# A change to a kernel

A Trainium2 kernel in raw Bass. Each change is traced through the code before it is run; then its result is given, and at the end why.

## The inputs

From the reference program:

~~~python
D_MODEL = 1024
BATCH = 1
SEQ = 512
DEPTH = 2
CHUNK = 64
D_FF = 2816
FFN_RES = 0.5
D_CONV = D_MODEL // 2
CONV_A_WIDTH = 31
N_HEADS_B = 8
HEAD_DIM = 64
D_ATTN = N_HEADS_B * HEAD_DIM
Q_BLOCK = 128
CONV_C_WIDTH = 3
D_SHORT = D_MODEL
N_EVEN = (DEPTH + 1) // 2
N_ODD = DEPTH // 2
D_IN_EVEN = 2 * D_CONV + 3 * D_ATTN + N_HEADS_B
D_IN_ODD = 3 * D_SHORT
EPS = 1e-6
kernel_name = "hybrid_conformer_fox_shortconv_trunk"
_drawn_inputs = setup_inputs
def setup_inputs(seed: int = 0) -> dict:
    key = jax.random.key(seed)
    ks = iter(jax.random.split(key, 32))
    f32 = jnp.float32
    def nrm(shape, fan_in):
        return jax.random.normal(next(ks), shape, f32) * (fan_in ** -0.5)
    def gain(shape):
        return 1.0 + 0.02 * jax.random.normal(next(ks), shape, f32)
    return {
        "x": jax.random.normal(next(ks), (BATCH, SEQ, D_MODEL), f32),
        "ffn1_norm": gain((DEPTH, D_MODEL)),
        "ffn1_w_gate": nrm((DEPTH, D_MODEL, D_FF), D_MODEL),
        "ffn1_w_up": nrm((DEPTH, D_MODEL, D_FF), D_MODEL),
        "ffn1_w_down": nrm((DEPTH, D_FF, D_MODEL), D_FF),
        "mix_norm": gain((DEPTH, D_MODEL)),
        "ffn2_norm": gain((DEPTH, D_MODEL)),
        "ffn2_w_gate": nrm((DEPTH, D_MODEL, D_FF), D_MODEL),
        "ffn2_w_up": nrm((DEPTH, D_MODEL, D_FF), D_MODEL),
        "ffn2_w_down": nrm((DEPTH, D_FF, D_MODEL), D_FF),
        "ev_w_in": nrm((N_EVEN, D_MODEL, D_IN_EVEN), D_MODEL),
        "ev_b_f": jax.random.uniform(next(ks), (N_EVEN, N_HEADS_B), f32, 1.0, 5.0),
        "ev_conv_w": nrm((N_EVEN, CONV_A_WIDTH, D_CONV), CONV_A_WIDTH),
        "ev_conv_b": 0.01 * jax.random.normal(next(ks), (N_EVEN, D_CONV), f32),
        "ev_conv_norm": gain((N_EVEN, D_CONV)),
        "ev_q_norm": gain((N_EVEN, HEAD_DIM)),
        "ev_k_norm": gain((N_EVEN, HEAD_DIM)),
        "ev_w_out": nrm((N_EVEN, D_CONV + D_ATTN, D_MODEL), D_CONV + D_ATTN),
        "od_w_in": nrm((N_ODD, D_MODEL, D_IN_ODD), D_MODEL),
        "od_conv_w": nrm((N_ODD, CONV_C_WIDTH, D_SHORT), CONV_C_WIDTH),
        "od_w_out": nrm((N_ODD, D_SHORT, D_MODEL), D_SHORT),
    }
def setup_inputs(seed=0):
    import zlib
    import numpy as np
    out = dict(_drawn_inputs(seed))
    spreads = {}
    factors = {'ffn1_norm': 3.495,
     'ffn2_norm': 4.824,
     'ev_conv_b': 5.274,
     'ev_conv_norm': 4.657,
     'ev_q_norm': 8.0,
     'ev_k_norm': 8.0}
    for name, (base, spread) in spreads.items():
        noise = np.random.default_rng([zlib.crc32(name.encode()), seed]).standard_normal(out[name].shape)
        drawn = base * np.exp(spread * noise) if base else spread * noise
        out[name] = __import__('jax').numpy.asarray(drawn.astype(out[name].dtype))
    for name, factor in factors.items():
        out[name] = (out[name] * factor).astype(out[name].dtype)
    return out
~~~

## The kernel

This version passes the check below. Parts that the changes do not touch are left out, as marked.

~~~python
import math
from contextlib import ExitStack
import concourse.bass as bass
from concourse import mybir
P = 128
BANKS = 8
EPS = 1e-6
MASKED = -1.0e30
LOG_EXP = "natural_log_exp_and_others"
class Phase:
    def __init__(self, kind, units, row_tiles, **more):
        self.kind, self.units, self.row_tiles = kind, units, row_tiles
# ... lines 13 to 20 left out
def plan(phases):
    unit = pair = gate_act = h = 0
    for n, ph in enumerate(phases):
        ph.unit0, ph.pair0, ph.act0, ph.h0, ph.pair_end = unit, pair, gate_act, h, pair
# ... lines 25 to 31 left out
        if n:
            phases[n - 1].next = ph
    return phases
def trunk(nc, t_in, out):
# ... lines 36 to 38 left out
    _, S, D = x_in.shape
    FF = t_in["ffn1_w_gate"].shape[2]
    CONV = t_in["ev_conv_w"].shape[2]
# ... lines 42 to 45 left out
    ATT = HEADS * HD
    WARM, WARM_BLOCK = (2, 2, 6, 2), 2
    KD, KF, TB = D // P, FF // P, S // P
    CB, AB = CONV // P, ATT // P
    HALF = KF // 2
    QK = 2 * AB
# ... lines 52 to 60 left out
    phases = plan(
# ... lines 62 to 73 left out
    A_GATE, VP, A_OUT = phases[2], phases[4], phases[5]
    LAST = phases[-1]
# ... lines 76 to 85 left out
    ROW = 4 * S
# ... lines 87 to 100 left out
    SQ = room(2 * ROW)
    sq, sum_hi, sum_lo = at("sq", [P, 2, S], f32, SQ), at("sum_hi", [P, S], f32r, SQ), at("sum_lo", [P, S], f32r, SQ + ROW)
# ... lines 103 to 112 left out
    V_Q = V_OD + TAPS_C * KD
    NVEC = V_Q + 2
    vec = own("vec", [P, NVEC])
    conv_w = own("conv_w", [P, TAPS * CB])
    qk_gain = own("qk_gain", [P, 2])
    TILE_ROWS = 4
    head_sel = own("head_sel", [P, TILE_ROWS])
    fan_rows, low_rows = own("fan_rows", [P, P], f32r), own("low_rows", [P, 1])
    wf_raw = own("wf_raw", [P, KD, HEADS])
    b_f, lo_row = own("b_f", [P, 1]), own("lo_row", [P, 1])
    rstd_col = own("rstd_col", [P, TB])
    neg_max = own("neg_max", [P, HEADS * TB])
    row_sum, row_inv = own("row_sum", [P, HEADS * TB]), own("row_inv", [P, HEADS * TB])
    mean_sq, log_mean = at("mean_sq", [P, S], f32, GATE), at("log_mean", [P, S], f32, GATE + ROW)
# ... lines 127 to 132 stand in the diff
    q_n, k_n = at("q_n", [P, AB, S], f32, H), at("k_n", [P, AB, S], f32, H + 2 * AB * ROW)
    VAT = H + 4 * AB * ROW
    v = at("v", [P, TB, ATT], f32, VAT)
    wf_hi, wf_lo = at("wf_hi", [P, KD, P], f32r, VAT), at("wf_lo", [P, KD, P], f32r, VAT + KD * P * 4)
    CAT = VAT + 2 * TB * ATT * 4
    cat_hi, cat_lo = at("cat_hi", [P, KD, S], f32r, CAT), at("cat_lo", [P, KD, S], f32r, CAT + KD * ROW)
    conv = at("conv", [P, CB, S], f32, CAT)
    qk_raw = at("qk_raw", [P, QK, S], f32, CAT + KD * ROW)
    AIN = CAT + 2 * KD * ROW
    a_in = at("a_in", [P, CB, S], f32, AIN)
    assert AIN + CB * ROW <= H + 2 * KF * ROW
    a_mean, a_log, a_rough, a_corr = (at(name, [P, S], f32, AIN + n * ROW)
                                       for n, name in enumerate(("a_mean", "a_log", "a_rough", "a_corr")))
    a_act = [at(f"a_act{b}", [P, S], f32, off)
             for b, off in enumerate((SCALED, HID, AIN + 2 * ROW, AIN + 3 * ROW))]
    assert HID == SCALED + ROW
    NORM_AT = H + (AB + 2) * ROW
    h_rough = at("h_rough", [P, S], f32, NORM_AT)
    h_mean, h_log = (at(name, [P, S], f32, H + (2 * AB + 2 + n) * ROW) for n, name in enumerate(("h_mean", "h_log")))
    head_rows = [at(f"head_rows{n}", [P, S], f32r, H + (4 * AB - 2 + n) * ROW) for n in range(2)]
    lf = [at(f"lf{i}", [P, S], f32, H + (AB + i) * ROW) for i in range(4)]
# ... lines 154 to 156 left out
    qk_sq_at = [sq[:, 0, :], sq[:, 1, :]] + [
# ... lines 158 to 162 left out
    PT = [XG + sum(HALF_ROWS) * WIDE * 4 * par for par in range(2)]
    pt = [[at(f"pt{par}{c}", [P, HALF_ROWS[c], WIDE], f32, PT[par] + c * TB * WIDE * 4)
           for c in range(2)] for par in range(2)]
    NPR = 8
    PROBS_B = PT[1] + sum(HALF_ROWS) * WIDE * 4
    assert PROBS_B + NPR // 2 * ROW <= XG + 2 * KD * ROW
    probs_a, probs_b = (at(name, [P, NPR // 2, S], f32, off)
                        for name, off in (("probs_a", CAT + KD * ROW), ("probs_b", PROBS_B)))
    y_hi, y_lo = at("y_hi", [P, KD, S], f32r, H), at("y_lo", [P, KD, S], f32r, H + KD * ROW)
    c_in = at("c_in", [P, KD, S], f32, H + 2 * KD * ROW)
    c_out = at("c_out", [P, KD, S], f32, H + 3 * KD * ROW)
    fin = at("fin", [P, 2, S], f32, XG)
    out_rows = at("out_rows", [P, 2, TB, P], f32, XG + 2 * ROW)
    assert end[0] <= nc.sbuf_top, (end[0], nc.sbuf_top)
# ... lines 177 to 183 stand in the diff
    EARLY = sum(ACT_TAPS_A) - sum(ACT_TAPS_A) // TAPS - 1
    PROD_HOME, PROD_PAST = [], []
    for n in range(len(ACT_TILES) * (TAPS - 1)):
        homes = range(4 if n < EARLY else len(tap_prod))
        past = {h: max([m for m in range(n) if PROD_HOME[m] == h], default=-1) for h in homes}
        PROD_HOME.append(min(homes, key=lambda h: past[h]))
# ... lines 190 to 196 stand in the diff
    TILES = HEADS * TB
    PAIRS = TILES // 2
    CHUNKS = PAIRS // 2
    INV_AT, TURN_AT, PT_AT, PV_AT, OUT_AT = 1, 2, 3, 5, 8
    STEPS = TB * (AB - 1) + OUT_AT + 1
    LAST_IN_BANK = 7
    NEXT_SPLIT = (6, 10, 13, 14)
    def every(t, offset, period, count):
        n = (t - offset) // period
        return n if t >= offset and (t - offset) % period == 0 and n < count else None
    def tile_of(i):
        return 2 * (i // (2 * TB)) + i % 2, Q_ORDER[i // 2 % TB]
    def score_bank(i):
        return 4 + i if i < 2 else (i - 2) % 4
# ... lines 211 to 220 left out
    with ExitStack() as ctx:
        bank = [ctx.enter_context(nc.psum_tensor(f"bank{i}", [P, S], f32)) for i in range(BANKS)]
# ... lines 223 to 233 left out
        whi_ready, wlo_ready, unit_done = sem("whi_ready"), sem("wlo_ready"), sem("unit_done")
        x_turned = sem("x_turned")
        x_new, xhi_ready, xlo_ready = sem("x_new"), sem("xhi_ready"), sem("xlo_ready")
        sq_ready, sq_added, sq_cleared = sem("sq_ready"), sem("sq_added"), sem("sq_cleared")
# ... lines 238 to 278 left out
        def unit_view(ph, tensor, slot, at_=0):
# ... lines 280 to 286 left out
        def _(sp):
# ... lines 288 to 336 left out
            for i in range(len(x_arrived)):
# ... lines 338 to 340 left out
                if i == 0:
                    load(phases[0], 0, 0)
            for ph in phases:
                for u in range(4):
                    if ph is not phases[0] or u > 0:
                        load(ph, 0, u)
                if ph is phases[0]:
# ... lines 348 to 357 left out
        def _(pool):
# ... lines 359 to 380 left out
            def add_squares(norm):
# ... lines 382 to 385 left out
                with pool.Fori(0, KD // 2) as g:
                    for half in range(2):
                        pool.wait_ge(sq_ready, g * 2 + (KD * norm + half + 1))
                        pool.tensor_tensor(sq_sum[:, :], sq_sum[:, :], sq[:, half, :], ALU.add)\
                            .then_inc(sq_added, 1)
                        pool.wait_ge(sq_added, g * 2 + (KD * norm + half + 1))
# ... lines 392 to 409 left out
            def norm_squares(n):
                b = (0, 1, 3, 2)[n]
                if b in DVE_TILES:
                    pool.wait_ge(conv_done, DVE_TILES.index(b) + 1)
                else:
                    pool.wait_ge(tap_added, (TAPS - 1) * (ACT_TILES.index(b) + 1))
                if n >= 2:
                    pool.wait_ge(a_added, n - 1)
                pool.tensor_tensor(sq[:, n % 2, :], conv[:, b, :], conv[:, b, :], ALU.mult).then_inc(a_sq, 1)
                if n:
                    pool.wait_ge(a_sq, n + 1)
                    first = sq[:, 0, :] if n == 1 else sq_sum[:, :]
                    pool.tensor_tensor(sq_sum[:, :], first, sq[:, n % 2, :], ALU.add).then_inc(a_added, 1)
            def gates(ph):
# ... lines 424 to 436 left out
                if ph is A_GATE:
# ... lines 438 to 445 left out
            for ph in phases:
# ... lines 447 to 467 left out
                if ph is A_GATE:
# ... lines 469 to 478 left out
                if ph is A_GATE:
                    add_taps(ACT_TAPS_NEXT + sum(ACT_TAPS_QK))
                if ph is VP:
                    add_taps(sum(ACT_TAPS_V) - sum(ACT_TAPS_T.values()))
                    pool.wait_ge(ssq_done, 2)
                    for t in range(STEPS):
# ... lines 485 to 491 left out
                        if t in A_SQ:
                            norm_squares(A_SQ.index(t))
# ... lines 494 to 496 left out
                if ph.kind in ("resid", "out") and ph.next_norm is not None:
                    if ph is A_OUT:
# ... lines 499 to 501 left out
        def _(act):
            act.dma_start(first_rows[:, :], t_in["ffn1_norm"].rearrange("l (k p) -> (l k) p", p=P))\
                .then_inc(first_arrived, 16)
            def split_hi(ph, g, u):
                if u >= 4 and isinstance(g, int) and g == ph.groups - 1:
                    ph, g, u = ph.next, 0, u - 4
                    if ph is None:
                        return
                n = ph.row_tiles * P
                i = ph.unit0 + u if not isinstance(g, int) else ph.unit0 + u + 4 * g
                if isinstance(g, int):
                    act.wait_ge(w_arrived[u % 4], 16 * (i // 4 + 1))
                    if ph.kind == "out" and i - ph.unit0 >= 2:
                        act.wait_ge(unit_done, i - 3)
                    elif i >= 2:
                        act.wait_ge(unit_done, i - 1)
                else:
                    act.wait_ge(w_arrived[u % 4], g * 16 + 16 * (i // 4 + 1))
                    act.wait_ge(unit_done, g * 4 + (i - 1))
                c0 = split_place(ph, u)
                act.activation(w_hi[:, u % 2, c0:c0 + n], raw[:, u % 4, 0:n], ACT.Copy).then_inc(whi_ready, 1)
            def new_x(j, half, norm):
                act.wait_ge(x_new, j + (KD * norm + 1))
                if norm > SPLIT_NORM and isinstance(j, int) and j == 0:
                    act.wait_ge(ssq_done, norm)
                if not isinstance(j, int) or KD * norm + j >= 2:
                    act.wait_ge(sq_added, j + (KD * norm - 1))
                one = bass.ds(j, 1)
                act.activation(xg_hi[:, one, :], x[:, one, :], ACT.Copy, scale=vec[:, bass.ds(j + GAIN_COL[norm], 1)])\
                    .then_inc(xhi_ready, 1)
                act.activation(sq[:, half:half + 1, :], x[:, one, :], ACT.Square).then_inc(sq_ready, 1)
            def first_high(j):
# ... lines 534 to 544 stand in the diff
                act.wait_ge(ready, n)
                act.activation(out_log, mean, ACT.Ln).then_inc(log_ready, 1)
                act.wait_ge(log_ready, logs[0])
                act.activation(out_rough, out_log, ACT.Exp, scale=-0.5).then_inc(done, 1)
            def head_root(n):
                norm_root(qk_mean, n, h_mean[:, :], h_log[:, :], h_rough[:, :], head_rough)
                act.wait_ge(head_rough, n)
                act.activation(bank[4 + n][:, :], h_rough[:, :], ACT.Square).then_inc(qk_root, 1)
            def head_hi(n):
                act.wait_ge(head_full, n)
                act.activation(head_rows[n - 1][:, :], bank[4 + n][:, :], ACT.Copy).then_inc(head_high, 1)
            def pair(ph):
                def group(g):
                    first = isinstance(g, int) and g == 0
                    for u in range(4):
                        f, par = g * 2 + u // 2, u // 2
                        if not (first and u in (1, 2)):
                            split_hi(ph, g, u + 2)
                        if first and u == 1:
                            split_hi(ph, g, 4)
                        if ph is A_GATE and first and u == 3:
# ... lines 566 to 569 left out
                        if first and u == 0:
                            if ph.norm != 1:
                                split_hi(ph, g, 3)
                            act.preload_act_table_set(LOG_EXP)
                            norm_root(mean_ready, ph.norm + 1, mean_sq[:, :], log_mean[:, :], rough[:, :], root_ready)
                            if ph.norm == 1:
                                split_hi(ph, g, 3)
                        if ph is A_GATE and not first and u == 2:
                            conv_taps(1)
                        if u % 2 == 0 and ph.gate != "none":
                            func = ACT.Silu if ph.gate == "silu" else ACT.Sigmoid
                            act.wait_ge(gate_scaled, f + (ph.pair0 + 1))
                            if not first:
                                act.wait_ge(gate_ready, f + (ph.pair0 - 1))
                            act.activation(acted[:, par, :], gate[:, par, :], func).then_inc(gate_acted, 1)
                        if ph is A_GATE and not first:
                            conv_taps(ACT_TAPS_A[u] - (1 if u == 1 else 0))
# ... lines 587 to 590 left out
            def run_groups(ph, group):
                peeled = 2 if ph is LAST else 1
# ... lines 593 to 599 left out
            def resid(ph):
                per_tile = 2 if ph.row_tiles == HALF else 1
                def group(g):
                    for u in range(4):
                        split_hi(ph, g, u + 2)
                        if u % per_tile == per_tile - 1 and ph.next_norm is not None:
                            j = g * (4 // per_tile) + u // per_tile
                            new_x(j, (u // per_tile) % 2, ph.next_norm)
                        if ph is LAST and u % 2 == 1:
                            send(g * 2 + u // 2 - 1, 1 - u // 2)
                run_groups(ph, group)
                if ph is LAST:
# ... lines 612 to 614 left out
            def merge(ph):
                for g in range(ph.groups):
                    for u in range(4):
                        if 4 * g + u < ph.units - 4:
                            split_hi(ph, g, u + 4)
                        elif u >= 2:
                            split_hi(ph, g, u + 2)
                        if (g, u) in SILU_AT:
                            conv_silu(SILU_AT.index((g, u)))
# ... lines 624 to 641 left out
            def conv_taps(n):
                for m in range(act_taps[0], min(act_taps[0] + n, TAPS * len(ACT_TILES))):
                    b, shift = ACT_TILES[m // TAPS], m % TAPS
                    k = TAPS - 1 - shift
                    wk = conv_w[:, k * CB + b:k * CB + b + 1]
                    if shift == 0:
                        act.wait_ge(pair_out, A_GATE.pair0 + b + 1)
                        act.activation(conv[:, b, :], a_in[:, b, :], ACT.Identity, scale=wk,
                                       bias=vec[:, V_CB + b:V_CB + b + 1]).then_inc(tap_made, 1)
                        continue
                    p = m - m // TAPS - 1
                    if PROD_PAST[p] >= 0:
                        act.wait_ge(tap_added, PROD_PAST[p] + 1)
                    act.activation(tap_prod[PROD_HOME[p]][:, 0:S - shift], a_in[:, b, 0:S - shift], ACT.Copy,
                                   scale=wk).then_inc(tap_made, 1)
                act_taps[0] += n
# ... lines 658 to 663 left out
            def value(tb):
                act.wait_ge(v_done, tb + 1)
                act.activation(v[:, tb, :], bank[tb][:, :], ACT.Copy, scale=rstd_col[:, tb:tb + 1]).then_inc(v_even, 1)
            def attention(ph):
                for t in range(STEPS):
                    if t == 1:
                        act.wait_ge(col_ready, 1)
                        value(0)
                        conv_taps(ACT_TAPS_V[4])
                        value(2)
                    if t in NEXT_SPLIT:
                        n = NEXT_SPLIT.index(t)
                        if n < 2:
                            split_hi(ph, 0, 4 + n)
                        else:
                            split_hi(A_OUT, 0, n)
                    j = every(t, OUT_AT, TB, AB)
                    if j is not None:
# ... lines 682 to 684 left out
                    if copied is not None and copied < PAIRS:
# ... lines 686 to 692 left out
                                           bank[4 + par][:, 0:(qb + 1) * P].rearrange("p (k q) -> p k q", q=P),
                                           ACT.Copy).then_inc(pt_ready, 1)
                    if t < PAIRS:
                        for i in (2 * t, 2 * t + 1):
                            n = (tile_of(i)[1] + 1) * P
                            act.wait_ge(max_ready, i + 1)
                            if i >= NPR:
                                act.wait_ge(probs_turned, i - NPR + 1)
                            act.activation(probs(i, n), bank[score_bank(i)][:, 0:n], ACT.Exp, bias=neg_max[:, i:i + 1],
                                           accum_out=row_sum[:, i:i + 1]).then_inc(exp_done, 1)
                    if t == A_ROOT:
                        norm_root(am_ready, 1, a_mean[:, :], a_log[:, :], a_rough[:, :], ar_ready)
            act.wait_ge(consts_ready, 3)
            act.activation(ident_b[:, :], ident[:, :], ACT.Copy).then_inc(identr_ready, 1)
# ... lines 707 to 721 stand in the diff
                    pair(ph)
                elif ph.kind == "resid":
                    resid(ph)
                elif ph.kind == "out":
                    merge(ph)
                elif ph.kind == "single":
                    for i in range(ph.units):
                        split_hi(ph, i // 4, i % 4 + 2)
                        act.wait_ge(y_out, i + 1)
                        act.activation(y_hi[:, i, :], hid[:, :], ACT.Copy).then_inc(yhi_ready, 1)
                elif ph.kind == "qk":
                    act.wait_ge(sel_ready, 4)
                    act.activation(mask_b[:, :], mask[:, :], ACT.Copy).then_inc(identr_ready, 1)
                    act.wait_ge(vec_ready, 2)
# ... lines 736 to 739 left out
                    conv_taps(ACT_TAPS_NEXT)
                    for i in range(ph.units):
                        if i == AB + 1:
                            head_hi(1)
                        split_hi(ph, i // 4, i % 4 + 2)
# ... lines 745 to 747 left out
                        act.activation(qk_sq_at[i % 4], bank[i % 4][:, :], ACT.Square).then_inc(qk_sq, 1)
# ... lines 749 to 760 left out
                        if i == AB:
                            head_root(1)
                        conv_taps(ACT_TAPS_QK[i])
                elif ph.kind == "v":
                    head_root(2)
                    conv_taps(ACT_TAPS_V[0])
                    head_hi(2)
                    split_hi(ph, 0, 2)
                    conv_taps(ACT_TAPS_V[1])
                    split_hi(ph, 0, 3)
                    conv_taps(ACT_TAPS_V[2])
                    conv_taps(ACT_TAPS_V[3])
                    attention(ph)
        @block.vector
        def _(dve):
# ... lines 776 to 787 left out
            def split_lo(ph, g, u):
                if u >= 4 and isinstance(g, int) and g == ph.groups - 1:
                    ph, g, u = ph.next, 0, u - 4
                    if ph is None:
                        return
                n = ph.row_tiles * P
                dve.wait_ge(whi_ready, g * 4 + (ph.unit0 + u + 1))
                c0 = split_place(ph, u)
                dve.tensor_tensor(w_lo[:, u % 2, c0:c0 + n], raw[:, u % 4, 0:n], raws(w_hi[:, u % 2, c0:c0 + n]),
                                  ALU.subtract).then_inc(wlo_ready, 1)
# ... lines 798 to 808 left out
            def conv_taps(n, late=False):
                for b, shift in tap_order[taps[0]:taps[0] + n]:
                    k = TAPS - 1 - shift
                    wk = conv_w[:, k * CB + b:k * CB + b + 1]
                    src = a_in[:, b, :] if late else bank[7][:, :]
                    if shift == 0:
                        if b == DVE_TILES[0]:
                            dve.wait_ge(pair_out, A_GATE.pair0 + b + 1)
                        else:
                            dve.wait_ge(conv_done, 1)
                            dve.tensor_copy(bank[7][:, :], a_in[:, b, :]).then_inc(conv_moved, 1)
                            dve.wait_ge(conv_moved, 1)
                        op = dve.tensor_scalar(conv[:, b, :], src, wk, vec[:, V_CB + b:V_CB + b + 1],
                                               ALU.mult, ALU.add)
                    else:
                        dve.wait_ge(step, tap_step[b])
                        op = dve.scalar_tensor_tensor(conv[:, b, shift:S], src[:, 0:S - shift], wk,
                                                      conv[:, b, shift:S], ALU.mult, ALU.add)
                    if k == 0:
                        op.then_inc(conv_done, 1)
                    else:
                        links[0] += 1
                        op.then_inc(step, 1)
                        tap_step[b] = links[0]
                taps[0] += n
            def pair(ph):
                def group(g):
                    first = isinstance(g, int) and g == 0
                    for u in range(4):
                        f, half = g * 2 + u // 2, u // 2
                        if ph is A_GATE and not first and u == 0:
# ... lines 840 to 843 left out
                        if not (first and u in (1, 2)):
                            split_lo(ph, g, u + 2)
                        if first and u == 1:
                            split_lo(ph, g, 4)
                        if first and u == 3 and ph is phases[0]:
# ... lines 849 to 851 left out
                        if first and u == 0:
# ... lines 853 to 855 left out
                            split_lo(ph, g, 3)
                            dve.wait_ge(root_ready, ph.norm + 1)
                            if ph is A_GATE:
# ... lines 859 to 863 left out
                        if u % 2 == 0:
                            dve.tensor_tensor(gate[:, half, :], bank[u][:, :], rstd[:, :], ALU.mult)\
                                .then_inc(gate_scaled, 1)
                            if ph is A_GATE:
                                conv_taps(TAPS_A[4 * g + u])
# ... lines 869 to 876 left out
                        elif ph.gate == "sigmoid":
                            dst = bank[7][:, :] if f == DVE_TILES[0] else a_in[:, f, :]
                            dve.tensor_tensor(dst, bank[u][:, :], scaled[:, :], ALU.mult).then_inc(pair_out, 1)
                            conv_taps(TAPS_A[4 * g + u])
# ... lines 881 to 898 left out
            def resid(ph):
                per_tile = 2 if ph.row_tiles == HALF else 1
                def group(g):
                    for u in range(4):
                        if u % per_tile == per_tile - 1:
# ... lines 904 to 907 left out
                            if ph is LAST:
                                if not isinstance(j, int) or j >= 2:
                                    dve.wait_ge(out_turned, j - 1)
                                dve.scalar_tensor_tensor(fin[:, half:half + 1, :], ps, ph.factor, x[:, one, :],
                                                         ALU.mult, ALU.add).then_inc(x_new, 1)
                            else:
                                dve.scalar_tensor_tensor(x[:, one, :], ps, ph.factor, x[:, one, :],
                                                         ALU.mult, ALU.add).then_inc(x_new, 1)
                        split_lo(ph, g, u + 2)
                        if u % per_tile == per_tile - 1 and ph is not LAST:
                            xg_low(j, ph.next_norm)
                run_groups(ph, group)
            def merge(ph):
                for g in range(ph.groups):
                    for u in range(4):
                        if g >= 2:
                            tile = out_unit(g, u)[0]
                            dve.wait_ge(unit_done, ph.unit0 + 4 * g + u + 1)
                            dve.tensor_tensor(x[:, tile, :], bank[tile][:, :], x[:, tile, :], ALU.add)\
                                .then_inc(x_new, 1)
                        if 4 * g + u < ph.units - 4:
                            split_lo(ph, g, u + 4)
                        elif u >= 2:
                            split_lo(ph, g, u + 2)
                        if (g, u) in SILU_AT:
                            b = SILU_AT.index((g, u))
# ... lines 934 to 938 left out
            def qk_scale(n):
                t = HEAD_ORDER[n]
                dst = q_n if t < AB else k_n
                dve.wait_ge(qgain_ready, 2)
                dve.wait_ge(qk_out, n + 1)
                dve.wait_ge(qk_fanned, n + 1)
                dve.scalar_tensor_tensor(dst[:, t % AB, :], qk_raw[:, n, :], qk_gain[:, t // AB:t // AB + 1],
                                         bank[4 + n % 2][:, :], ALU.mult, ALU.mult).then_inc(qk_scaled, 1)
            def head_mean(n):
                dve.wait_ge(qk_sum, AB * n)
# ... lines 949 to 972 left out
            def value(tb):
                if tb < TB - 1:
                    dve.wait_ge(v_done, tb + 1)
                else:
                    dve.wait_ge(unit_done, VP.unit0 + VP.units)
                dve.tensor_scalar(v[:, tb, :], bank[tb][:, :], rstd_col[:, tb:tb + 1], None, ALU.mult)\
                    .then_inc(v_odd, 1)
            def maxima(t):
                for i in (2 * t, 2 * t + 1):
                    n = (tile_of(i)[1] + 1) * P
                    dve.wait_ge(scores_done, i + 1)
                    dve.tensor_reduce(neg_max[:, i:i + 1], bank[score_bank(i)][:, 0:n], AX.X, ALU.max, negate=True)\
                        .then_inc(max_ready, 1)
            def attention(ph):
                head_mean(2)
                conv_taps(TAPS_V[0])
                head_invert(2)
                head_lo(2)
# ... lines 991 to 1004 stand in the diff
                    if 0 <= t - INV_AT < PAIRS:
                        cols = slice(2 * (t - INV_AT), 2 * (t - INV_AT) + 2)
                        dve.wait_ge(exp_done, 2 * (t - INV_AT) + 2)
                        dve.reciprocal(row_inv[:, cols], row_sum[:, cols]).then_inc(inv_ready, 1)
                        i = 2 * (t - INV_AT)
                        n = (tile_of(i)[1] + 1) * P
                        dve.wait_ge(inv_ready, t - INV_AT + 1)
                        dve.tensor_scalar(probs(i, n), probs(i, n), row_inv[:, i:i + 1], None, ALU.mult)\
# ... lines 1013 to 1021 stand in the diff
                    if j is not None:
# ... lines 1023 to 1029 stand in the diff
                        n = NEXT_SPLIT.index(t)
                        if n < 2:
                            split_lo(ph, 0, 4 + n)
                        else:
                            split_lo(A_OUT, 0, n)
            def first_low(j):
                dve.wait_ge(xhi_ready, j + 1)
# ... lines 1037 to 1058 stand in the diff
                elif ph.kind == "resid":
                    resid(ph)
                elif ph.kind == "out":
                    merge(ph)
                elif ph.kind == "single":
                    for i in range(ph.units):
                        split_lo(ph, i // 4, i % 4 + 2)
                        dve.wait_ge(unit_done, ph.unit0 + i + 1)
                        dve.wait_ge(y_gated, i + 1)
                        if i:
                            dve.wait_ge(ylo_ready, i)
                        dve.tensor_tensor(hid[:, :], bank[i % 4][:, :], c_out[:, i, :], ALU.mult).then_inc(y_out, 1)
                        dve.wait_ge(yhi_ready, i + 1)
                        dve.tensor_tensor(y_lo[:, i, :], hid[:, :], raws(y_hi[:, i, :]), ALU.subtract)\
                            .then_inc(ylo_ready, 1)
                elif ph.kind == "qk":
# ... lines 1075 to 1077 left out
                    conv_taps(TAPS_NEXT)
                    for i in range(ph.units):
                        if i in QK_FANS:
                            qk_scale(QK_FANS[i])
                            qk_scale(QK_FANS[i] + 1)
                        if i == AB + 1:
                            head_lo(1)
                        split_lo(ph, i // 4, i % 4 + 2)
# ... lines 1086 to 1099 left out
                        if i == AB:
                            head_mean(1)
                        if i == AB + 2:
# ... lines 1103 to 1106 left out
                        conv_taps(TAPS_QK[i])
                        if i == AB:
# ... lines 1109 to 1112 left out
        def _(pe):
# ... lines 1114 to 1119 left out
            def run_groups(ph, group):
                peeled = 2 if ph is LAST else 1
# ... lines 1122 to 1126 left out
            def projection(ph, g, u, wait_x=False, before=None):
                if before is not turn_in:
                    pe.wait_ge(wlo_ready, g * 4 + (ph.unit0 + u + 1))
                wh, wl = weights(ph, u)
                for k in range(KD):
                    if before:
                        before(k)
                    if wait_x:
                        pe.wait_ge(xlo_ready, KD * ph.norm + k + 1)
                    last = product(bank[u][:, :], (wh[:, k, :], wl[:, k, :]), (xg_hi[:, k, :], xg_lo[:, k, :]),
                                   k == 0, k == KD - 1)
                last.then_inc(unit_done, 1)
            def pair(ph):
                def group(g):
                    first = isinstance(g, int) and g == 0
                    for u in range(4):
# ... lines 1143 to 1150 stand in the diff
                            for k in range(KD):
                                last = product(bank[5][:, :], (wf_hi[:, k, :], wf_lo[:, k, :]),
# ... lines 1153 to 1159 stand in the diff
                                         ident[0:NVEC - FIRST, 0:NVEC - FIRST]).then_inc(vec_turned, 1)
                            pe.wait_ge(conv_arrived, 16)
                            pe.transpose(bank[7][:, P:P + TAPS * CB], conv_rows[:, :],
                                         ident[0:TAPS * CB, 0:TAPS * CB]).then_inc(vec_turned, 1)
                        if first and u == (1 if ph.norm >= SPLIT_NORM else 0) and ph is not phases[0]:
                            sum_squares(ph)
                run_groups(ph, group)
            def sum_squares(ph):
                if ph.norm < SPLIT_NORM:
                    pe.wait_ge(sq_added, KD * (ph.norm + 1))
                    pe.matmul(bank[6][:, :], ones[:, :], sq_sum[:, :], start=True, stop=True).then_inc(ssq_done, 1)
                    return
                pe.wait_ge(onesr_ready, 1)
# ... lines 1173 to 1178 stand in the diff
            def turn_x(j):
                n = len(TURN_BANKS)
                if j >= n:
                    pe.wait_ge(x_new, j - n + 1)
                    pe.wait_ge(xlo_ready, j - n + 1)
                if j == WARM_BLOCK:
                    warm(WARM[2])
                if j % (KD // len(x_arrived)) == 0:
                    pe.wait_ge(x_arrived[j // (KD // len(x_arrived))], 16)
                for tb in range(TB):
                    last = pe.transpose(bank[TURN_BANKS[j % n]][:, tb * P:(tb + 1) * P], x_rows[:, tb, j * P:(j + 1) * P],
                                        ident[:, :])
                last.then_inc(x_turned, 1)
            def turn_in(k):
# ... lines 1193 to 1198 left out
            def resid(ph):
                per_tile = 2 if ph.row_tiles == HALF else 1
                hi, lo = SRC[ph.source]
                x0 = KD * ph.next_norm if ph is not LAST else X_LAST
                def group(g):
                    first = isinstance(g, int) and g == 0
                    for u in range(4):
# ... lines 1206 to 1208 left out
                        if part == 0 and (not isinstance(j, int) or j >= 2):
                            pe.wait_ge(x_new, j + (x0 - 1))
                        for k in range(ph.row_tiles):
                            kk = part * ph.row_tiles + k
                            if first and j == 0:
                                if ph.source == "h":
                                    pe.wait_ge(hlo_ready, phases[phases.index(ph) - 1].h0 + kk + 1)
# ... lines 1216 to 1221 left out
                        if ph is LAST and part == 1:
                            if half == 1 or not first:
                                turn_out(j - 1, 1 - half)
                run_groups(ph, group)
                if ph is LAST:
                    turn_out(KD - 1, 1)
            X_LAST = KD * 6
            def turn_out(j, half):
                pe.wait_ge(x_new, j + (X_LAST + 1))
                if not isinstance(j, int) or j >= 2:
                    pe.wait_ge(out_staged, j - 1)
                for tb in range(TB):
                    last = pe.transpose(bank[6 + half][:, tb * P:(tb + 1) * P], fin[:, half, tb * P:(tb + 1) * P],
# ... lines 1235 to 1281 left out
            def attention():
# ... lines 1283 to 1307 left out
                for t in range(STEPS):
# ... lines 1309 to 1315 left out
                    if chunk is not None:
# ... lines 1317 to 1321 left out
                    if t in MERGE_AT:
                        n = MERGE_AT.index(t)
# ... lines 1324 to 1329 left out
            def fan(n):
                if n == 0:
                    pe.wait_ge(fan_ready, 9)
                    pe.wait_ge(col_ready, 1)
                if n % AB == 0:
                    pe.wait_ge(qk_rstd, n // AB + 1)
                if n >= 2:
                    pe.wait_ge(qk_scaled, n - 1)
                rows = slice(n % AB * 32, n % AB * 32 + TILE_ROWS)
                pe.matmul(bank[4 + n % 2][:, :], fan_rows[rows, :], head_rows[n // AB][rows, :], start=True, stop=True)\
                    .then_inc(qk_fanned, 1)
            def head_sums(n0):
                if n0:
                    pe.wait_ge(qk_mean, 1)
                for n in range(n0, n0 + AB):
# ... lines 1345 to 1353 left out
            for ph in phases:
# ... lines 1355 to 1367 left out
                elif ph.kind == "qk":
                    pe.wait_ge(rstd_ready, 2)
                    for tb in range(TB):
                        last = pe.transpose(bank[4][:, tb * P:(tb + 1) * P], rstd[:, tb * P:(tb + 1) * P], ident[:, :])
                    last.then_inc(col_done, 1)
                    pe.wait_ge(sel_ready, 4)
                    for i in range(ph.units):
# ... lines 1375 to 1379 left out
                        if i == AB:
                            head_sums(0)
                        if i in QK_FANS:
                            fan(QK_FANS[i])
                            fan(QK_FANS[i] + 1)
                elif ph.kind == "v":
                    for u in range(ph.units):
                        pe.wait_ge(wlo_ready, ph.unit0 + u + 1)
                        wh, wl = weights(ph, u)
                        for tb in range(TB):
                            if u == 0:
                                pe.wait_ge(qk_out, QK - TB + tb + 1)
                            ts = slice(tb * P, (tb + 1) * P)
                            for k in range(2):
                                kk = 2 * u + k
                                last = product(bank[tb][:, :], (xg_hi[:, kk, ts], xg_lo[:, kk, ts]),
                                               (wh[:, k, :], wl[:, k, :]), kk == 0, kk == KD - 1)
                            if tb == TB - 1:
                                last.then_inc(unit_done, 1)
                            elif u == ph.units - 1:
                                last.then_inc(v_done, 1)
# ... lines 1401 to 1407 stand in the diff
_INS = ["x", "ffn1_norm", "ffn1_w_gate", "ffn1_w_up", "ffn1_w_down", "mix_norm", "ffn2_norm", "ffn2_w_gate",
        "ffn2_w_up", "ffn2_w_down", "ev_w_in", "ev_b_f", "ev_conv_w", "ev_conv_b", "ev_conv_norm", "ev_q_norm",
        "ev_k_norm", "ev_w_out", "od_w_in", "od_conv_w", "od_w_out"]
def kernel(**inputs):
    import numpy as np
    from concourse import bacc
    from concourse.bass_utils import run_bass_kernel_spmd
    nc = bacc.Bacc("TRN2", target_bir_lowering=False, num_devices=1)
    arrays, t_in = {}, {}
    for name in _INS:
        a = np.ascontiguousarray(inputs[name])
        arrays[f"in_{name}"] = a
        t_in[name] = nc.dram_tensor(f"in_{name}", a.shape, mybir.dt.from_np(a.dtype), kind="ExternalInput").ap()
    out = nc.dram_tensor("out", inputs["x"].shape, mybir.dt.float32, kind="ExternalOutput").ap()
    trunk(nc, t_in, out)
    return run_bass_kernel_spmd(nc, [arrays], core_ids=[0]).results[0]["out"]
~~~

## The check

Each version is built for the chip and then run in the instruction-level simulator with its race detector on. The run must end, and the outputs must be finite and agree with the reference within bounds. A version can fail by a data race, a semaphore race, a deadlock, NaN or inf, wrong values, a read of memory that it has not written, or a refusal by the build. The simulator fills memory that was never written with NaN and refuses most reads of bytes that still belong to an earlier tile.

## Change 1, to the kernel above

~~~diff
--- before.py
+++ after.py
@@ -127,6 +127,7 @@
     rough, corr = at("rough", [P, S], f32, ACTED), at("corr", [P, S], f32, ACTED + ROW)
     x_rows = at("x_rows", [P, TB, D], f32, H)
     TURN_BANKS = (1, 2, 3, 4, 5)
+    COPIES = [0, 1, 2, 5, 6, 7, 3, 4]
     first_rows = at("first_rows", [FIRST, P], f32, H + TB * D * 4)
     vec_rows = at("vec_rows", [NVEC - FIRST, P], f32, H + TB * D * 4 + 4 * P)
     conv_rows = at("conv_rows", [TAPS * CB, P], f32, H + TB * D * 4 + 8 * P)
@@ -177,7 +178,7 @@
     DVE_TILES, ACT_TILES = [0, 2], [1, 3]
     TAPS_A, TAPS_NEXT, TAPS_QK = [0, 4, 3, 4, 4, 4, 4, 4], 1, [3, 4, 0, 4, 2, 3, 1, 0]
     assert sum(TAPS_A) + TAPS_NEXT + TAPS_QK[0] == TAPS
-    TAPS_V, TAPS_T = [2, 2, 2, 2, 2, 3, 4], 0
+    TAPS_V, TAPS_T = [2, 2, 3, 3, 3], 1
     ACT_TAPS_A, ACT_TAPS_NEXT, ACT_TAPS_QK, ACT_TAPS_V = [3, 4, 4, 3], 5, [4, 3, 4, 4, 3, 4, 3, 3], [3, 3, 4, 5, 0]
     ACT_TAPS_T = {t: 1 for t in range(2, 4)}
     assert sum(ACT_TAPS_A + ACT_TAPS_QK + ACT_TAPS_V) + ACT_TAPS_NEXT == TAPS * len(ACT_TILES)
@@ -190,7 +191,7 @@
         PROD_PAST.append(past[PROD_HOME[n]])
     HEAD_ORDER = [half * AB + j for j in range(AB) for half in range(2)]
     CUM_AT = 5
-    QK_FANS, V_SUMS, V_FANS = {6: 0, 7: 2}, (0, 0), [(1, 2), (1, 3), (2, 0), (2, 1)]
+    QK_FANS, V_SUMS, V_FANS = {6: 0, 7: 2}, (0, 0), {(1, 2): AB, (2, 0): AB + 2}
     V_SCORES = [(2, 3), (3, 2)]
     Q_ORDER = [TB - 1, TB - 2, 1, 0]
     SPLIT_NORM = 2
@@ -534,11 +535,11 @@
                 act.wait_ge(x_turned, j + 1)
                 act.activation(xg_hi[:, j, :], bank[TURN_BANKS[j % len(TURN_BANKS)]][:, :], ACT.Copy,
                                scale=vec[:, j + GAIN_COL[0]:j + GAIN_COL[0] + 1]).then_inc(xhi_ready, 1)
-            def first_square(j):
-                act.wait_ge(x_new, j + 1)
-                if j >= 2:
-                    act.wait_ge(sq_added, j - 1)
-                act.activation(sq[:, j % 2, :], x[:, j, :], ACT.Square).then_inc(sq_ready, 1)
+            def first_square(n):
+                act.wait_ge(x_new, n + 1)
+                if n >= 2:
+                    act.wait_ge(sq_added, n - 1)
+                act.activation(sq[:, n % 2, :], x[:, COPIES[n], :], ACT.Square).then_inc(sq_ready, 1)
             logs = [0]
             def norm_root(ready, n, mean, out_log, out_rough, done):
                 logs[0] += 1
@@ -707,15 +708,15 @@
             act.wait_ge(first_ready, 1)
             for j in (0, 1):
                 first_high(j)
+            split_hi(phases[0], 0, 0)
             first_square(0)
-            split_hi(phases[0], 0, 0)
             for j in (2, 3):
                 first_high(j)
+            first_square(1)
             for j in range(4, KD):
-                first_square(j - 3)
                 first_high(j)
             split_hi(phases[0], 0, 1)
-            for j in (KD - 3, KD - 2, KD - 1):
+            for j in range(2, KD):
                 first_square(j)
             for ph in phases:
                 if ph.kind == "pair":
@@ -991,14 +992,12 @@
                 split_lo(ph, 0, 2)
                 conv_taps(TAPS_V[1])
                 qk_scale(4)
+                qk_scale(5)
                 conv_taps(TAPS_V[2])
-                qk_scale(5)
-                conv_taps(TAPS_V[3])
                 split_lo(ph, 0, 3)
                 qk_scale(6)
-                conv_taps(TAPS_V[4])
                 qk_scale(7)
-                conv_taps(TAPS_V[5])
+                conv_taps(TAPS_V[3])
                 for t in range(STEPS):
                     if t == 0:
                         maxima(0)
@@ -1013,9 +1012,9 @@
                             .then_inc(probs_even, 1)
                     if t == 1:
                         value(1)
-                        conv_taps(TAPS_V[6])
+                        conv_taps(TAPS_V[4])
+                        value(3)
                         maxima(1)
-                        value(3)
                     if 2 <= t < PAIRS:
                         maxima(t)
                     j = every(t, OUT_AT, TB, AB)
@@ -1023,7 +1022,7 @@
                         dve.wait_ge(ohi_ready, j + 1)
                         dve.tensor_tensor(cat_lo[:, CB + j, :], bank[6 + j % 2][:, :], raws(cat_hi[:, CB + j, :]),
                                           ALU.subtract).then_inc(olo_ready, 1)
-                    if t >= 2:
+                    if t >= 3:
                         conv_taps(TAPS_T, late=t >= LAST_IN_BANK)
                     conv_norm(t)
                     if t in NEXT_SPLIT:
@@ -1037,22 +1036,26 @@
                 dve.scalar_tensor_tensor(xg_lo[:, j, :], bank[TURN_BANKS[j % len(TURN_BANKS)]][:, :],
                                          vec[:, j + GAIN_COL[0]:j + GAIN_COL[0] + 1], raws(xg_hi[:, j, :]),
                                          ALU.mult, ALU.subtract).then_inc(xlo_ready, 1)
-            def first_copy(j):
+            def first_copy(n):
+                j = COPIES[n]
                 dve.tensor_copy(x[:, j, :], bank[TURN_BANKS[j % len(TURN_BANKS)]][:, :]).then_inc(x_new, 1)
             dve.wait_ge(first_turned, 1)
             dve.tensor_copy(vec[:, 0:FIRST], bank[7][:, 0:FIRST]).then_inc(first_ready, 1)
             dve.wait_ge(first_ready, 1)
             for j in (0, 1):
                 first_low(j)
+            split_lo(phases[0], 0, 0)
+            for j in (0, 1):
                 first_copy(j)
-            split_lo(phases[0], 0, 0)
-            for j in range(2, KD):
+            for j in (2, 3):
                 first_low(j)
-                if 3 <= j < KD - 1:
-                    first_copy(j - 1)
+            first_copy(2)
+            for j in range(4, KD):
+                first_low(j)
+            first_copy(3)
             split_lo(phases[0], 0, 1)
-            for j in (KD - 2, KD - 1):
-                first_copy(j)
+            for n in range(4, KD):
+                first_copy(n)
             for ph in phases:
                 if ph.kind == "pair":
                     pair(ph)
@@ -1143,8 +1146,10 @@
                         if not first:
                             pe.wait_ge((gate_scaled, pair_out)[u % 2], g * 2 + (ph.pair0 + u // 2 - 1))
                         hook = None
-                        if first and ph is phases[0] and u == 0:
-                            hook = turn_in
+                        if first and ph is phases[0] and u:
+                            pe.wait_ge(x_new, u + 3)
+                        if first and ph is phases[0] and u in (0, 2):
+                            hook = late_squares if u else turn_in
                         projection(ph, g, u, wait_x=first and u == 0, before=hook)
                         if ph is A_GATE and not first and u == 2:
                             pe.wait_ge(wflo_ready, 1)
@@ -1153,7 +1158,6 @@
                                                (xg_hi[:, k, :], xg_lo[:, k, :]), k == 0, k == KD - 1)
                             last.then_inc(f_done, 1)
                         if first and u == 1 and ph is phases[0]:
-                            sum_squares(ph)
                             pe.wait_ge(first_ready, 1)
                             pe.wait_ge(vec_arrived, 16 * 9)
                             pe.transpose(bank[7][:, 0:NVEC - FIRST], vec_rows[:, :],
@@ -1173,6 +1177,9 @@
                 pe.wait_ge(sumlo_ready, ph.norm - SPLIT_NORM + 1)
                 pe.matmul(bank[6][:, :], ones_r[:, :], sum_hi[:, :], start=True, stop=False)
                 pe.matmul(bank[6][:, :], ones_r[:, :], sum_lo[:, :], start=False, stop=True).then_inc(ssq_done, 1)
+            def late_squares(k):
+                if k == KD // 2:
+                    sum_squares(phases[0])
             def warm(n):
                 for _ in range(n):
                     pe.matmul(bank[6][:, 0:P], ones[:, :], ident[:, :], start=True, stop=True)
@@ -1401,7 +1408,8 @@
                             if (u, tb) == V_SUMS:
                                 head_sums(AB)
                             elif (u, tb) in V_FANS:
-                                fan(AB + V_FANS.index((u, tb)))
+                                fan(V_FANS[u, tb])
+                                fan(V_FANS[u, tb] + 1)
                             if (u, tb) in V_SCORES:
                                 scores(V_SCORES.index((u, tb)))
                     attention()
~~~

### Trace

1. The hunks in order.
 - COPIES is a new order for copying transposed x tiles out of PSUM.
 - TAPS_V and TAPS_T move the last four DVE conv taps from attention step 1 to steps 3 to 6.
 - V_FANS becomes a map, with two fans per place.
 - first_square and first_copy index through COPIES; their order against the highs, lows and splits changes on ACT and DVE.
 - DVE attention: qk_scale(5) directly follows qk_scale(4), value(3) precedes maxima(1), and taps run from t >= 3.
 - PE pair: waits on x_new are added for u = 1..3, and sum_squares of norm 0 moves from after u=1 into u=2 at k=4.
 - PE value phase: fan pairs at (1,2) and (2,0).

2. Bank reuse while x is turned. TURN_BANKS gives tiles 0..7 the banks 1,2,3,4,5,1,2,3. `turn_x(5)` waits x_new >= 1 and xlo_ready >= 1; copy 0 is tile 0, bank 1. `turn_x(6)` waits 2, and copy 1 is tile 1, bank 2. `turn_x(7)` waits 3, and copy 2 is tile 2, bank 3. The first three entries of COPIES are 0,1,2, so each count still names the right tile.

3. Does a projection overwrite a tile not yet copied? Copies n=3,4,5 are tiles 5,6,7 in banks 1,2,3. The new wait `pe.wait_ge(x_new, u + 3)` gives 4, 5, 6 for u=1,2,3. Bank 1 is written after copy 3, bank 2 after copy 4, bank 3 after copy 5. Copies 3 to 7 are issued after first_low(7), which waited xhi_ready >= 8, so both other readers of these banks are finished by each wait. Tiles 3 and 4 stay in banks 4 and 5 until copies 6 and 7; the PE passes sq_added >= 8 in u=2, which implies x_new = 8, before any later use of those banks. The map and the waits agree.

4. Is each copy reading a filled bank without meeting another engine? Copy 0 and copy 1 follow lows 0 and 1, copy 2 follows low 3, and the rest follow low 7. ACT's high 7 on bank 3 needs turn 7, which needs copy 2. High 5 on bank 1 needs copy 0. No PSUM collision is left.

5. Squares. `first_square(n)` waits x_new >= n+1 and reads x tile COPIES[n], the tile the nth copy wrote. For n >= 2 it waits sq_added >= n-1, the addition of n-2 from the same half. Pool adds in order of n and a sum does not care which tile came first. Each tile appears once in COPIES.

6. Deadlock at the start. ACT: high 0,1; split_hi 0; sq 0; high 2,3; sq 1; high 4..7; split_hi 1; sq 2..7. DVE: low 0,1; split_lo 0; copy 0,1; low 2,3; copy 2; low 4..7; copy 3; split_lo 1; copy 4..7. Sq 0 needs copy 0, which needs whi_ready 1, issued ahead of it. Sq 1 needs copy 1, ahead of low 2. Turn 7 needs copy 2, which needs low 3 and turn 3 only. Split_lo 1 needs whi_ready 2, issued after high 7. turn_in is left out, but no DVE or ACT item depends on a turn later than its own index, so any look-ahead runs.

7. sum_squares at u=2, k=4. Could ssq_done be wanted by something that u=2 needs? Unit 2 needs wlo_ready 3. ACT issues `split_hi(ph, g, u + 2)` for u=0 before norm_root, needing unit_done 1; DVE issues split_lo of unit 2 before its mean. Split 3 needs unit_done 2, and unit 1 completes without ssq_done. sq_added 8 comes from Pool's adds, fed by ACT and DVE work preceding the phase loop. The matmul writes bank 6 while bank 2's group is open; the Trainium skill's PSUM page limits a start's clearing to its own bank, so the bank 2 sum survives. `before is not turn_in` holds for late_squares, so the wlo_ready wait is kept.

8. The vec and conv transposes now run without sum_squares ahead. They wait first_ready, vec_arrived and conv_arrived and write bank 7, whose only earlier reader is finished at first_ready. Their sources start 8 rows into H, which the first h tiles do not reach. This closes.

9. Fans. fan(4) waits qk_scaled 3 and fan(5) waits 4, both reached in qk. fan(6) and fan(7) at (2,0) wait 5 and 6, which are qk_scale(4) and (5); those need only fans 4, 5. Unit 2's split_lo precedes qk_scale(4). DVE's split_lo 3 before qk_scale(6) needs unit_done for u=1, reached at (1,3), ahead of (2,0). No cycle. Banks 4 and 5 alternate, and each fan waits on the scale that read its bank two before. qk_scale(5) writes k_n tile 2 over h_mean; its fan stands behind fan(4), which waited qk_rstd 2, after h_mean was consumed.

10. Tap counts. TAPS_A sums to 27, TAPS_NEXT 1, TAPS_QK 17: 45. New TAPS_V sums to 13, giving 58. One tap at each of t = 3,4,5,6 gives 62 = 2 x 31. Later calls slice an exhausted list. The old sum was 45 + 17 = 62. Nothing is lost.

11. These four taps read bank 7, since late is false until t=7. Does the PE write bank 7 first? Scores use banks 0..5, probability turns 4 and 5, outputs 6 + j%2. With PV_AT 5 and two pairs per chunk, head pair 1 starts about t=9, after turning probabilities scaled at DVE step 7 or later, which queue behind the t=6 tap. VectorE is strict FIFO by the skill's PSUM page. The next-phase split at t=6 also follows the tap. Exact chunk lines are left out; the printed ones leave room.

12. conv_done 2 now comes at t=6. Pool's fourth square (b=2) waits for it. A cycle needs Pool to block on it before work that DVE t <= 6 uses. Exp of pair 5 needs pair 1 turned, Pool work of about step 2; score banks reach little further. Pool's third square, b=3, needs ACT's taps, the last of which Pool still adds at t=3, so the fourth should sit later. A_SQ and conv_norm's steps are left out, and remain the unseen risk.

13. value(3) before maxima(1): it waits for all value units and reads bank 3; maxima(1) reads banks 0 and 1. The last unit's completion does not depend on maxima(1), and the scores before it use banks 4 and 5 and then 0 and 1. ACT's value(0), value(2) are independent. Closed.

14. Weighing: no certain fault appears. The riskiest visible access is the PE writing banks 1..3 over tiles 5..7, closed by `pe.wait_ge(x_new, u + 3)` together with COPIES. The remaining doubt is the later conv_done against hidden steps, a possible deadlock. The forecast is a pass.

Verdict before the run: it passes the check (chance of passing: 82 in 100).

### Result

The version passed the check. It also gave the right result on a Trainium2 chip.

## Why change 1 passed

A near version failed with a data race:

~~~text
PsumBankConflict: PSUM bank conflict (core 0): PE WRITE(bank1) and the earlier DVE READ(bank1) both use PSUM bank 1, partitions 0-31, and nothing orders them: the earlier instruction is DVE instruction #17 and engine PE is only synchronized with DVE instructions through #14.
Prior Instruction I-3103 : DVE TensorCopy out=[dt.float32@x_49_set+2560:[[4096, 128], [1, 512]]] in=[dt.float32@bank1_set:[[512, 128], [1, 512]]]  update:S[x_new]++1
[cut]
~~~

From that version to this one:

~~~diff
--- before.py
+++ after.py
@@ -128,4 +128,5 @@
     x_rows = at("x_rows", [P, TB, D], f32, H)
     TURN_BANKS = (1, 2, 3, 4, 5)
+    COPIES = [0, 1, 2, 5, 6, 7, 3, 4]
     first_rows = at("first_rows", [FIRST, P], f32, H + TB * D * 4)
     vec_rows = at("vec_rows", [NVEC - FIRST, P], f32, H + TB * D * 4 + 4 * P)
@@ -535,9 +536,9 @@
                 act.activation(xg_hi[:, j, :], bank[TURN_BANKS[j % len(TURN_BANKS)]][:, :], ACT.Copy,
                                scale=vec[:, j + GAIN_COL[0]:j + GAIN_COL[0] + 1]).then_inc(xhi_ready, 1)
-            def first_square(j):
-                act.wait_ge(x_new, j + 1)
-                if j >= 2:
-                    act.wait_ge(sq_added, j - 1)
-                act.activation(sq[:, j % 2, :], x[:, j, :], ACT.Square).then_inc(sq_ready, 1)
+            def first_square(n):
+                act.wait_ge(x_new, n + 1)
+                if n >= 2:
+                    act.wait_ge(sq_added, n - 1)
+                act.activation(sq[:, n % 2, :], x[:, COPIES[n], :], ACT.Square).then_inc(sq_ready, 1)
             logs = [0]
             def norm_root(ready, n, mean, out_log, out_rough, done):
@@ -1036,5 +1037,6 @@
                                          vec[:, j + GAIN_COL[0]:j + GAIN_COL[0] + 1], raws(xg_hi[:, j, :]),
                                          ALU.mult, ALU.subtract).then_inc(xlo_ready, 1)
-            def first_copy(j):
+            def first_copy(n):
+                j = COPIES[n]
                 dve.tensor_copy(x[:, j, :], bank[TURN_BANKS[j % len(TURN_BANKS)]][:, :]).then_inc(x_new, 1)
             dve.wait_ge(first_turned, 1)
@@ -1051,7 +1053,8 @@
             for j in range(4, KD):
                 first_low(j)
+            first_copy(3)
             split_lo(phases[0], 0, 1)
-            for j in range(3, KD):
-                first_copy(j)
+            for n in range(4, KD):
+                first_copy(n)
             for ph in phases:
                 if ph.kind == "pair":
@@ -1144,4 +1147,6 @@
                             pe.wait_ge((gate_scaled, pair_out)[u % 2], g * 2 + (ph.pair0 + u // 2 - 1))
                         hook = None
+                        if first and ph is phases[0] and u:
+                            pe.wait_ge(x_new, u + 3)
                         if first and ph is phases[0] and u in (0, 2):
                             hook = late_squares if u else turn_in
~~~

The easiest place to break was the reuse of banks 1 to 3. `TURN_BANKS` puts tiles 5, 6 and 7 there, and units 1, 2 and 3 of the first pair phase write the same banks. In this version `COPIES` makes tiles 5, 6, 7 copies n = 3, 4, 5. `pe.wait_ge(x_new, u + 3)` asks for 4, 5, 6, so each bank has been copied out before its unit starts. `first_copy(3)` also stands before `split_lo(phases[0], 0, 1)`.

The near version copied tiles 3 to 7 in natural order after that split, with no such wait. Counted from the `vec` copy, DVE instruction 14 is `split_lo(phases[0], 0, 1)`, 15 and 16 copy tiles 3 and 4, and 17 copies tile 5. The message agrees: offset 2560 is 5 x 512, the source is bank1, and PE was synchronised only through #14. That matches the unit 1 wait `wlo_ready` >= 2.

The kernel before the change issued `first_copy(5)` inside the loop, ahead of the same split, so `wlo_ready` covered bank 1. The deciding rule, from the message, is that two engines may not use one PSUM bank and partitions unordered. The skill's PSUM page says the same of bank and quadrant.

The trace in hindsight. The forecast was right. Step 3 decided it, pairing counts 4, 5, 6 with tiles 5, 6, 7 and banks 1, 2, 3; steps 2 and 5 confirmed the same map for the turns and squares. One clause of step 6 is false: copies and squares can depend on turns later than their own index, since copy 2 stands behind `first_low(3)`, copy 3 behind `first_low(7)` and square 1 behind `first_high(3)`. Its conclusion holds, because the highs and lows depend on no later turn, and the copies that turns 5 to 7 wait for need turn 3 at most. Steps 6, 11, 12 and 13 rested partly on left-out lines: `turn_in`, the chunk code, `A_SQ` and the `conv_norm` steps, and the body of `scores`. The doubt in step 12, a later `conv_done` blocking Pool, is settled by the result, since the run ended. The bank 7 doubt of step 11 is settled too: no conflict was reported between the four late taps and PE.

To carry over. When copies out of PSUM banks are moved past the semaphore that used to cover them, number the instructions on the copying engine and check that each later writer of a bank waits for a count that includes that bank's own copy. If the copy order is permuted, recheck which tile each count names.
